# A change to a kernel

A Trainium2 kernel in raw Bass. Each change is traced through the code before it is run; then its result is given, and at the end why.

## The inputs

From the reference program:

~~~python
D_MODEL = 1024
BATCH = 1
SEQ = 512
DEPTH = 1
DEC_BATCH = 8
DEC_SEQ = 8
PAST_LEN = 4096
PAGE_SIZE = 128
RET_HEADS = 4
RET_DK = 128
RET_DV = 128
GLA_HEADS = 4
GLA_DK = 64
GLA_DV = 128
GLA_GATE_RANK = 16
GLA_GATE_NORM = 16.0
CHUNK = 64
ROPE_BASE = 10000.0
N_EXPERTS = 64
TOP_K = 8
N_GROUPS = 8
TOPK_GROUPS = 4
EXPERT_FF = 256
SHARED_FF = 256
ROUTED_SCALE = 2.5
MOE_BLOCK = 128
EPS = 1e-6
RET_QK_W = RET_HEADS * RET_DK
RET_V_W = RET_HEADS * RET_DV
GLA_QK_W = GLA_HEADS * GLA_DK
GLA_V_W = GLA_HEADS * GLA_DV
MIX_W = RET_V_W + GLA_V_W
IN_WIDTHS = (RET_QK_W, RET_QK_W, RET_V_W, RET_V_W,
             GLA_QK_W, GLA_QK_W, GLA_V_W, GLA_V_W, GLA_GATE_RANK)
IN_W = sum(IN_WIDTHS)
IN_SPLITS = tuple(int(s) for s in np.cumsum(IN_WIDTHS)[:-1])
kernel_name = "hybrid_retention_gla_moe_step"
_drawn_inputs = setup_inputs
def setup_inputs(seed: int = 0) -> dict:
    key = jax.random.key(seed)
    ks = jax.random.split(key, 32)
    f32 = jnp.float32
    def nrm(k, shape, scale):
        return jax.random.normal(k, shape, f32) * scale
    L = DEPTH
    D = D_MODEL
    return {
        "x_prompt": nrm(ks[0], (BATCH, SEQ, D), 1.0),
        "x_sample": nrm(ks[1], (DEC_BATCH, DEC_SEQ, D), 1.0),
        "state_ret": nrm(ks[2], (L, DEC_BATCH, RET_HEADS, RET_DK, RET_DV), 0.5),
        "state_gla": nrm(ks[3], (L, DEC_BATCH, GLA_HEADS, GLA_DK, GLA_DV), 1.0),
        "c_prompt": nrm(ks[4], (BATCH, D), 1.0),
        "c_sample": nrm(ks[5], (DEC_BATCH, D), 1.0),
        "w_ada": nrm(ks[6], (L, D, 6 * D), 0.2 * D ** -0.5),
        "b_ada": nrm(ks[7], (L, 6 * D), 0.02),
        "norm_pre_mix": 1.0 + nrm(ks[8], (L, D), 0.05),
        "norm_post_mix": 1.0 + nrm(ks[9], (L, D), 0.05),
        "norm_pre_ffn": 1.0 + nrm(ks[10], (L, D), 0.05),
        "norm_post_ffn": 1.0 + nrm(ks[11], (L, D), 0.05),
        "w_in": nrm(ks[12], (L, D, IN_W), D ** -0.5),
        "gla_gate_up": nrm(ks[13], (L, GLA_GATE_RANK, GLA_QK_W), GLA_GATE_RANK ** -0.5),
        "gla_gate_bias": nrm(ks[14], (L, GLA_QK_W), 0.1),
        "ret_norm_w": 1.0 + nrm(ks[15], (L, RET_HEADS, RET_DV), 0.05),
        "ret_norm_b": nrm(ks[16], (L, RET_HEADS, RET_DV), 0.02),
        "gla_norm_w": 1.0 + nrm(ks[17], (L, GLA_HEADS, GLA_DV), 0.05),
        "w_out": nrm(ks[18], (L, MIX_W, D), MIX_W ** -0.5),
        "w_router": nrm(ks[19], (L, D, N_EXPERTS), D ** -0.5),
        "router_bias": nrm(ks[20], (L, N_EXPERTS), 0.01),
        "w_exp_gate": nrm(ks[21], (L, N_EXPERTS, D, EXPERT_FF), D ** -0.5),
        "w_exp_up": nrm(ks[22], (L, N_EXPERTS, D, EXPERT_FF), D ** -0.5),
        "w_exp_down": nrm(ks[23], (L, N_EXPERTS, EXPERT_FF, D), EXPERT_FF ** -0.5),
        "w_sh_gate": nrm(ks[24], (L, D, SHARED_FF), D ** -0.5),
        "w_sh_up": nrm(ks[25], (L, D, SHARED_FF), D ** -0.5),
        "w_sh_down": nrm(ks[26], (L, SHARED_FF, D), SHARED_FF ** -0.5),
    }
def setup_inputs(seed=0):
    import zlib
    import numpy as np
    out = dict(_drawn_inputs(seed))
    spreads = {}
    factors = {'norm_post_mix': 6.328,
     'norm_pre_ffn': 2.808,
     'norm_post_ffn': 8.0,
     'ret_norm_w': 6.888,
     'ret_norm_b': 8.0,
     'gla_norm_w': 5.802}
    for name, (base, spread) in spreads.items():
        noise = np.random.default_rng([zlib.crc32(name.encode()), seed]).standard_normal(out[name].shape)
        drawn = base * np.exp(spread * noise) if base else spread * noise
        out[name] = jnp.asarray(drawn.astype(out[name].dtype))
    for name, factor in factors.items():
        out[name] = (out[name] * factor).astype(out[name].dtype)
    return out
~~~

## The kernel

This version passes the check below. Parts that the changes do not touch are left out, as marked.

~~~python
import concourse.bass as bass
from concourse import mybir
from concourse.alu_op_type import AluOpType as ALU
from contextlib import ExitStack
import numpy as np
F32 = mybir.dt.float32
F32R = mybir.dt.float32r
BF16 = mybir.dt.bfloat16
I32 = mybir.dt.int32
U32 = mybir.dt.uint32
ACT = mybir.ActivationFunctionType
AX = mybir.AxisListType
P = 128
D = 1024
KT = D // P
SEQ, SB, SS = 512, 8, 8
NS = SB * SS
N = SEQ + NS
PT = SEQ // P
NT = PT + 1
ROWS = [P] * PT + [NS]
H, DK, GK, DV, RANK = 4, 128, 64, 128, 16
HP = H // 2
CH = 64
NCH = SEQ // CH
RET_W, GK_W = H * DK, H * GK
# ... lines 27 to 31 left out
C_GA = C_GG + RET_W
IN_W = C_GA + RANK
# ... lines 34 to 39 left out
NCOND = 1 + SB
CG = 32
# ... lines 42 to 51 left out
AHEAD = 5
GATHER_AHEAD = 4
SPLIT = 7
PARTS = ((0, 4), (4, SPLIT))
XQ = 128
INFO = 6
# ... lines 58 to 71 left out
CONST_W = _width
FIRST_W = _consts["ones"][0]
MOD0 = CONST_W
PROJ0 = MOD0 + 6 * D
WORK0 = PROJ0 + NT * IN_W
HT0 = WORK0 + 10752
# ... lines 78 to 112 left out
    half = DK // 2
# ... lines 114 to 129 left out
    put("selp", np.tile(np.eye(CG)[:, [0] * P], (4, 1)))
# ... lines 131 to 138 left out
def hybrid_step(nc, x_prompt, x_sample, state_ret, state_gla, c_prompt, c_sample, w_ada, b_ada, norm_pre_mix,
# ... lines 140 to 143 left out
    with ctx:
# ... lines 145 to 148 left out
        def over_arena(name, at, shape, dt=F32R):
            with nc.sbuf_tensor(name + "_from", [P, at], F32), nc.sbuf_tensor(name, shape, dt) as t:
                return t
        GW = 300
        NG = IN_W // GW
# ... lines 154 to 160 left out
        down_lo = over_arena("down_lo", MOD0 + FK * D, [P, FK, D])
        actT_hi = over_arena("actT_hi", MOD0 + 2 * FK * D, [P, 2, FK, T])
        actT_lo = over_arena("actT_lo", MOD0 + 2 * FK * D + 2 * FK * T, [P, 2, FK, T])
        gu_hi = [over_arena(f"gu_hi{n}", at, [P, 2, SPLIT, FF]) for n, at in enumerate((WORK0 + W_COLS[0] + W_COLS[1], HT0))]
        gu_lo = [over_arena(f"gu_lo{n}", at, [P, 2, KT, FF]) for n, at in enumerate(GU_AT)]
        w_gu = [over_arena(f"w_gu{n}", at, [P, 2, KT, FF], F32) for n, at in enumerate(GU_AT)]
        POS0 = PROJ0 + 10 * D
# ... lines 168 to 175 left out
        def region(at, *dims, rows=P, start=0):
            n = int(np.prod(dims))
            v = arena[start:start + rows, at:at + n]
            if len(dims) == 2:
                return v.rearrange("p (a b) -> p a b", a=dims[0])
            if len(dims) == 3:
                return v.rearrange("p (a b c) -> p a b c", a=dims[0], b=dims[1])
            if len(dims) == 4:
                return v.rearrange("p (a b c d) -> p a b c d", a=dims[0], b=dims[1], c=dims[2])
            return v
        def K(name, rows=P):
            o, n = _consts[name]
            return arena[0:rows, o:o + n]
        ident = K("ident")
        proj = region(PROJ0, NT, IN_W)
        hT = region(HT0, KT, N)
        cond = region(_consts["dret"][0] + D, D, rows=NCOND)
        NC1 = KT // 2
        w_mod1 = [region(PROJ0 + n * KT * 512, KT, 512) for n in range(3)]
        xT = region(PROJ0 + 3 * KT * 512, KT, N)
        mod1 = [region(PROJ0 + 3 * KT * 512 + KT * N + n * 512, 512) for n in range(2)]
        assert 3 * KT * 512 + KT * N + 2 * 512 <= NT * IN_W
# ... lines 198 to 209 stand in the diff
        x_pair = region(HT0, 2, D)
        assert WORK0 + 3 * KT * GW == WORK0 + 7200 and 4800 + D <= 6 * D and KT * (SEQ + 2 * NS) == 5 * D
        x_buf = region(WORK0 + 8192, 2, D)
        w_in_buf = region(WORK0, KT, GW)
# ... lines 214 to 218 left out
        sq_junk2 = region(PROJ0 + 6 * D, D)
        bc2_tmp = region(PROJ0 + 5 * D, D)
# ... lines 221 to 228 left out
        rot = region(WORK0 + 8192, 4, 2 * H * 64)
        qkT = region(HT0, 2 * H, N)
        pr = region(WORK0 + 2048, 2, 1280)
        PR_OFF = [0, 512, 896, 1152]
        pr_s = region(WORK0 + 4608, NS, rows=NS)
        qm_r = region(WORK0 + 4672, SB, NS)
        qg_r = region(WORK0 + 5184, NS)
        v_by_seq = region(WORK0 + 5248, SB, DV, rows=NS)
        ret_out = region(WORK0 + 6272, H, DV)
        gated = [region(at, 2, GK_W) for at in (WORK0, WORK0 + 512, WORK0 + 1024, WORK0 + 1536, WORK0 + 10240)]
        glT = region(WORK0 + 2560, 3, HP, P)
        p_gla = region(WORK0 + 3328, H, P)
        s_gla = region(WORK0 + 3840, NCH + 1, HP, DV)
        z_buf = region(WORK0 + 6784, NT, GK_W)
        ex = region(WORK0 + 6784, 4, GK_W)
        softplus = region(WORK0 + 8064, NT, GK_W)
# ... lines 245 to 264 left out
        def small(*dims, rows=P):
            at = small_at[0]
# ... lines 267 to 306 left out
        ps = ctx.enter_context(nc.psum_tensor("ps", [P, 8, 512], F32))
        xT_ps = ps[:, 4:6, :].rearrange("p b (q n) -> p (b q) n", n=XQ)[:, :, 0:T]
        s_const = sem("consts_in")
        s_cond = sem("cond_in")
        s_rows = sem("rows_first_sample_rows_and_gla_state_in")
        s_small = sem("small_in")
        s_wada = [sem(f"w_ada_in{n}") for n in range(4)]
        s_ada = sem("w_ada_used")
# ... lines 315 to 319 left out
        s_fold = sem("mod_folded")
# ... lines 321 to 329 left out
        s_wlo = sem("w_in_low_ready")
# ... lines 331 to 336 left out
        s_pj_ev = sem("proj_prompt_ready")
        s_pjh = sem("proj_sample_half_ready")
        s_pjs = sem("proj_sample_ready")
# ... lines 340 to 448 left out
        D_BANK, END_BANK = 7, 1
# ... lines 450 to 461 left out
        @block.sync
        def _(sp):
# ... lines 464 to 469 stand in the diff
                sp.dma_start(w_in_buf, win[:, :, bass.ds(g * GW, GW)]).then_inc(s_win, 16)
            for t in range(2):
                sp.dma_start(x_tile[t], tok_rows(x_prompt, x_sample, t)).then_inc(s_x[t], 16)
            sp.dma_start(x_pair, x_prompt[0, 2 * P:4 * P, :].rearrange("(t p) d -> p t d", p=P)).then_inc(s_fx, 16)
            sp.dma_start(x_tile[PT][0:NS], tok_rows(x_prompt, x_sample, PT)).then_inc(s_rows, 16)
            sp.dma_start(first_rows.rearrange("p a k -> p (a k)"), norm_pre_mix[:, :]).then_inc(s_rows, 16)
            load_mod1(0)
            win = w_in[0].rearrange("(k p) n -> p k n", p=P)
            load_win(0)
# ... lines 479 to 482 left out
            sp.wait_ge(s_wlo, 1)
            load_win(1)
# ... lines 485 to 513 stand in the diff
            mod_row = mod_rows.rearrange("(g c r) n -> g r c n", g=2, c=4)
            mod_all = mod_rows.rearrange("(c r) n -> r c n", c=8)
            def load_w_out(k, n, s):
                sp.dma_start(w_out_buf[:, k:k + n], w_out[0, k * P:(k + n) * P].rearrange("(k p) n -> p k n", p=P)).then_inc(s, 16)
# ... lines 518 to 548 stand in the diff
            sp.wait_ge(s_mst, 16)
            sp.dma_start(bc2[:, 0:2].rearrange("p a (c n) -> p (a c) n", n=512), mod_row[0, 0:1].broadcast_to([P, 4, 512])).then_inc(s_bc2, 16)
            for i in range(14, 16):
                load_mod2(i)
# ... lines 553 to 559 left out
            store_mod2(1)
# ... lines 561 to 563 left out
            sp.dma_start(bc2[:, 2].rearrange("p (c n) -> p c n", n=512), mod_row[1, 0:1, 0:2].broadcast_to([P, 2, 512])).then_inc(s_bc2, 16)
# ... lines 565 to 573 left out
            for n, w in enumerate((w_sh_gate, w_sh_up)):
                sp.dma_start(w_sh[:, :, n * FF:(n + 1) * FF],
                             w[0].rearrange("(p k) f -> p k f", k=KT)).then_inc(s_rows, 16)
            sp.dma_start(w_sh_down_buf, w_sh_down[0].rearrange("(p k) d -> p k d", k=FK)).then_inc(s_rows, 16)
            sp.wait_ge(s_mt, 6)
            for b in range(SB):
                sp.dma_start(bc2_sample[b * SS:(b + 1) * SS].rearrange("p a (c n) -> p (a c) n", n=512),
                             mod_all[1 + b:2 + b, 0:6].broadcast_to([SS, 6, 512])).then_inc(s_bcg, 16)
# ... lines 582 to 628 left out
            sp.dma_start(bcg2[0].rearrange("p (c n) -> p c n", n=512), mod_row[1, 0:1, 2:4].broadcast_to([P, 2, 512])).then_inc(s_bcg, 16)
            for b in range(SB):
                sp.dma_start(bcg2[1][b * SS:(b + 1) * SS].rearrange("p (c n) -> p c n", n=512),
                             mod_row[1, 1 + b:2 + b, 2:4].broadcast_to([SS, 2, 512])).then_inc(s_bcg, 16)
            last = last_turn(sp)
# ... lines 634 to 638 left out
            def rank_rows(to, first, k, t):
                sp.dma_start(to[0:ROWS[t], 0:k], by_rank[t * P:t * P + ROWS[t], first:first + k]).then_inc(s_yb[t], 16)
            load_down(last * U + RING, RING, True)
            sp.wait_ge(s_free, last * U + 2)
            for t in range(2):
                sp.wait_ge(s_gu, last * U + (t + 1))
                rank_rows(ranks_low[t], 0, 4, t)
            load_down(last * U + 3, 3, True)
            for t in range(2, NT):
                if t == 2:
                    sp.wait_ge(s_gu, last * U + 3)
# ... lines 650 to 652 left out
            sp.wait_ge(s_gu, last * U + 4)
            for rows, buf in kept(N, shared):
                sp.dma_start(buf, rows).then_inc(s_bcg, 16)
            sp.wait_ge(s_free, last * U + 4)
            sp.wait_ge(s_dlo, last * U + 3)
# ... lines 658 to 660 left out
            sp.wait_ge(s_y, last * U + U)
# ... lines 662 to 673 left out
        def _(g):
            steps = [0]
            def step(ins):
                steps[0] += 1
                ins.then_inc(s_g, 1)
                g.wait_ge(s_g, steps[0])
# ... lines 680 to 734 left out
            last = last_turn(g)
# ... lines 736 to 739 left out
            g.wait_ge(s_ys[U - 1], 16 * last + 16)
# ... lines 741 to 746 left out
        def _(a):
            steps = [0]
            def step(ins):
                steps[0] += 1
                ins.then_inc(s_a, 1)
                a.wait_ge(s_a, steps[0])
# ... lines 753 to 757 left out
            a.sem_inc(s_pj_ev, PT)
# ... lines 759 to 761 left out
            def square(t):
# ... lines 763 to 767 left out
                else:
                    a.wait_ge(s_rows, 32)
# ... lines 770 to 772 left out
            def xT_first_half(t):
                R = ROWS[t]
                a.wait_ge(s_tr, 2 * t + 1)
                a.activation(xT[:, 0:4, t * P:t * P + R], ps[:, 2 * (t % 2)].rearrange("p (k r) -> p k r", k=4)[:, :, 0:R],
                             ACT.Copy).then_inc(s_hT, 1)
# ... lines 778 to 782 left out
            def hT_high_part(c):
                a.wait_ge(s_fold, c + 1)
                if c == 0:
                    a.wait_ge(s_hT, NT)
                    a.wait_ge(s_hTl, NT)
                for k in (2 * c, 2 * c + 1):
# ... lines 789 to 796 stand in the diff
            for t in range(2, NT):
# ... lines 798 to 806 stand in the diff
                    a.activation(proj[0:ROWS[t], t, bass.ds(g * GW, GW)], ps[0:ROWS[t], t, 0:GW],
                                 ACT.Copy).then_inc(s_pj_ev, 1)
            high_part(1, 1)
            projected(0)
            with a.Fori(1, NG // 2) as i:
# ... lines 812 to 814 left out
            projected(NG - 1)
# ... lines 816 to 973 left out
            def gate_up_high(j, b, part, turns):
# ... lines 975 to 977 left out
                ks = slice(*PARTS[part])
                a.activation(gu_hi[b % RING][:, :, ks], w_gu[b % U][:, :, ks], ACT.Copy).then_inc(s_ghi, 1)
# ... lines 980 to 1024 left out
            last = last_turn(a)
            with a.Fori(0, last) as i:
                turn(i, False)
            turn(last, True)
# ... lines 1029 to 1034 left out
        def _(v):
            steps = [0]
            def step(ins):
                steps[0] += 1
                ins.then_inc(s_v, 1)
                v.wait_ge(s_v, steps[0])
            def mark(ins, s, k):
                ins.then_inc(s, 1)
                v.wait_ge(s, k)
# ... lines 1044 to 1052 left out
            def mod1_fold(c):
                ks = slice(2 * c, 2 * c + 2)
                cols = ps[:, 7, P + c * 4 * NCOND:P + (c + 1) * 4 * NCOND].rearrange("p (a k c) -> p a k c", a=2, k=2)
                def wide(n):
                    return first_rows[:, n, ks].unsqueeze(2).broadcast_to([P, 2, NCOND])
                v.wait_ge(s_mod_T, c + 1)
# ... lines 1059 to 1072 stand in the diff
                h4 = h.rearrange("p k (b s) -> p k b s", b=SB)
                by_token = [a[:, ks, 1:NCOND].unsqueeze(3).broadcast_to([P, 2, SB, SS]) for a in (scale1, shift1)]
                step(v.tensor_tensor(h4, h4, by_token[0], ALU.mult))
                step(v.tensor_tensor(h4, h4, by_token[1], ALU.add))
                step(v.tensor_copy(hT_sample[:, ks, 0:NS], h))
                v.tensor_tensor(hT_sample[:, ks, NS:2 * NS], h, hT_sample[:, ks, 0:NS].bitcast(F32), ALU.subtract).then_inc(s_hTl, 1)
            def low_part(g, b):
                v.wait_ge(s_whi, g + 1)
                v.tensor_tensor(w_lo[b][:, :, :], w_in_buf, w_hi[b][:, :, :].bitcast(F32), ALU.subtract).then_inc(s_wlo, 1)
            def sample_projected(g):
# ... lines 1083 to 1086 left out
                v.tensor_tensor(to, to, ps[NS:2 * NS, PT, 0:GW], ALU.add).then_inc(s_pjs, 1)
            v.sem_inc(s_pjs, 1)
            step(v.memset(condT_wide, 0.0))
            v.wait_ge(s_cT, 1)
            v.tensor_copy(condT_wide[:, :, 0:NCOND], ps[:, 7, 0:KT * NCOND].rearrange("p (k c) -> p k c", k=KT)).then_inc(s_cTs, 1)
            step(v.tensor_copy(condT[:, :, :], ps[:, 7, 0:KT * NCOND].rearrange("p (k c) -> p k c", k=KT)))
# ... lines 1093 to 1096 left out
                x_scaled(t)
            xT_second_half(PT - 1)
            xT_second_half(PT)
# ... lines 1100 to 1119 stand in the diff
                lo, hi = qk[:, :, 0], qk[:, :, 1]
                c = K("cos", R)[:, t * 64:(t + 1) * 64].unsqueeze(1).broadcast_to([R, 2 * H, 64])
                s = K("sin", R)[:, t * 64:(t + 1) * 64].unsqueeze(1).broadcast_to([R, 2 * H, 64])
# ... lines 1123 to 1125 left out
                step(v.tensor_tensor(lo, r4[0], r4[1], ALU.subtract))
                mark(v.tensor_tensor(hi, r4[2], r4[3], ALU.add), s_rot, t + 1)
            with v.Fori(0, 2) as i:
# ... lines 1129 to 1137 stand in the diff
                    rotate(g - 6)
            for g in range(NG - 2, NG):
                sample_projected(g)
            v.wait_ge(s_pj_ev, (NG + 1) * PT)
            v.wait_ge(s_pjs, NG + 1)
            v.wait_ge(s_small, 16 * 4)
            for t in range(NT):
# ... lines 1145 to 1147 left out
                kp = K("kpow", R)[:, t * H:(t + 1) * H].unsqueeze(2).broadcast_to([R, H, DK])
                mark(v.tensor_tensor(kk, kk, kp, ALU.mult), s_ks, t + 1)
            v.wait_ge(s_gat, 1)
            step(v.tensor_copy(gaT[:, 0:SEQ], ps[0:RANK, 7, 0:SEQ]))
            mark(v.tensor_copy(gaT[:, SEQ:N], ps[0:RANK, 6, 0:NS]), s_gate, 1)
            def gate_logits():
                bias = gate_bias[:, :].unsqueeze(1).broadcast_to([P, 2, GK_W])
# ... lines 1155 to 1159 left out
            def log_gates():
                v.wait_ge(s_l, 2)
                for part in ((slice(0, P), slice(0, PT)), (slice(0, NS), PT)):
                    v.scalar_tensor_tensor(out=ls_buf[part], in0=z_buf[part], scalar=0.0, in1=softplus[part],
                                           op0=ALU.min, op1=ALU.subtract).then_inc(s_ls, 1)
            def gate_qk(t):
# ... lines 1166 to 1172 left out
                mark(v.tensor_tensor(k, k, ex[0:R, 1], ALU.mult), s_gm, t + 1)
# ... lines 1174 to 1243 left out
            def state_step(i):
                h, half = i // 2, i % 2
                rows, hp = slice((h % 2) * GK, (h % 2 + 1) * GK), h // 2
                st = s0_gla[rows, half * 4:half * 4 + 4, hp, :]
                step(v.tensor_tensor(st, st, dec_s[rows, hp, half * 4:half * 4 + 4].unsqueeze(2).broadcast_to([GK, 4, DV]), ALU.mult))
                v.wait_ge(s_gkv, i + 1)
                mark(v.tensor_tensor(st, st, ps[rows, GKV_BANK[i]].rearrange("p (b v) -> p b v", b=4), ALU.add), s_gkve, i + 1)
# ... lines 1251 to 1253 left out
            for t in range(NT):
# ... lines 1255 to 1257 left out
                if t == PT:
                    v.wait_ge(s_gte, 2 * NT)
                    for hp in range(HP):
                        mark(v.tensor_tensor(qm_g[:, hp], glT[:, 2, hp, 0:NS].unsqueeze(1).broadcast_to([P, SB, NS]),
                                             K("seq_cols").rearrange("p (b n) -> p b n", b=SB), ALU.mult), s_qm, hp + 1)
                v.wait_ge(s_gs, t + 1)
                m = K("maskg", P) if t < PT else K("maskg_s", NS)
                for odd in range(2):
                    o = v.tensor_tensor(p_gla[0:R, odd:H:2, 0:R],
                                        ps[0:R, GS_BANK[odd]].rearrange("p (h r) -> p h r", h=H)[:, odd:H:2, 0:R],
                                        m.unsqueeze(1).broadcast_to([R, HP, R]), ALU.mult)
                    if odd:
                        mark(o, s_gp, t + 1)
# ... lines 1271 to 1274 left out
                if t < PT:
                    v.wait_ge(s_kv, t + 1)
                    for c in range(2):
                        n = 2 * t + c
                        for hp in range(HP):
                            o = v.scalar_tensor_tensor(
# ... lines 1281 to 1292 stand in the diff
            v.wait_ge(s_go, PT + H)
            step(v.memset(taken[:, PT, :], 0.0))
# ... lines 1295 to 1297 left out
            for c, name in enumerate(("tok_high", "tok_low")):
                step(v.tensor_copy(inf[:, 0:E, :, c], K(name).unsqueeze(1).broadcast_to([P, E, NT])))
# ... lines 1300 to 1302 left out
            def residual(t):
# ... lines 1304 to 1313 left out
                else:
                    for half in range(2):
                        c = slice(half * 512, half * 512 + 512)
                        step(v.scalar_tensor_tensor(out=x1[0:R, t, c], in0=ps[half * NS:(half + 1) * NS, half], scalar=rstd[0:R, 1, t:t + 1],
                                                    in1=rows[0:R, 0, c], op0=ALU.mult, op1=ALU.mult))
                mark(v.tensor_tensor(x1[0:R, t], x1[0:R, t], x_buf[0:R, t % 2], ALU.add), s_x1, t + 1)
# ... lines 1320 to 1433 left out
            def slot_info(j, b):
                v.wait_ge(s_info, j + 1)
                at = INFO * j if isinstance(j, int) else j * INFO
                v.tensor_copy(slot_info_kept[0:T, bass.ds(at, INFO)], ps[0:T, 7, 0:INFO]).then_inc(s_kept, 1)
# ... lines 1438 to 1440 left out
            def row_and_weight(j, b):
                v.wait_ge(s_idx, j + 1)
                at = INFO * j if isinstance(j, int) else j * INFO
                v.tensor_reduce(slot_w[0:T, b:b + 1], slot_info_kept[0:T, bass.ds(at + 3, 3)], AX.X, ALU.add).then_inc(s_wt, 1)
# ... lines 1445 to 1458 left out
            def gate_up_low(j, b, part):
                v.wait_ge(s_ghi, j * 2 + (part + 1))
                ks = slice(*PARTS[part])
# ... lines 1462 to 1489 left out
            def turn(i, is_last):
                for b in range(U):
                    if not is_last or b + AHEAD < U:
                        at = slot_at(i * U + (b + AHEAD))
# ... lines 1494 to 1534 left out
            last = last_turn(v)
# ... lines 1536 to 1547 left out
        def _(pe):
            pe.wait_ge(s_const, 16)
            pe.wait_ge(s_silu, 1)
            for k in range(KT):
                o = pe.transpose(ps[:, 7, k * NCOND:(k + 1) * NCOND], cond[:, k * P:(k + 1) * P], ident[0:NCOND, 0:NCOND])
            o.then_inc(s_cT, 1)
            pe.wait_ge(s_cTs, 1)
            def mod1_product(c):
                pe.wait_ge(s_wada[c], 16)
                if c >= 2:
                    pe.wait_ge(s_mod_ev, c - 1)
                for k in range(KT):
                    q = k % 4
                    o = pe.matmul(ps[q * CG:(q + 1) * CG, 5 + c % 2], condT_wide[:, k, :], w_mod1[c % 3][:, k], start=(k < 4), stop=(k >= 4))
                o.then_inc(s_mod, 1)
            def mod1_columns(c):
                pe.wait_ge(s_mod_ev, c + 1)
                for m in range(4):
                    at = P + (c * 4 + m) * NCOND
                    o = pe.matmul(ps[:, 7, at:at + NCOND], mod1[c % 2][:, m * P:(m + 1) * P], K("sum4")[:, 0:NCOND], start=True, stop=True)
                o.then_inc(s_mod_T, 1)
# ... lines 1569 to 1578 left out
            def x_tile_transposed(t):
                R = ROWS[t]
                pe.wait_ge(s_h, t + 1)
                for half in range(2):
                    if t >= 2:
                        pe.wait_ge((s_hT, s_hTl)[half], t - 1)
                    for k in range(4):
# ... lines 1586 to 1593 stand in the diff
                        cols = slice(t * P, (t + 1) * P)
                        for n, (x, w) in enumerate(((hT_hi, w_hi[0]), (hT_hi, w_lo[0]), (hT_lo, w_hi[0]))):
                            o = pe.matmul(ps[:, t, 0:GW], x[:, k, cols], w[:, k], start=(k == 0 and n == 0), stop=(k == KT - 1 and n == 2))
                        if k == KT - 1:
                            o.then_inc(s_pj, 1)
# ... lines 1599 to 1605 stand in the diff
                    pe.wait_ge(s_pjs, g + 1)
                    for k in range(KT):
                        for n, w in enumerate((w_hi[b], w_lo[b])):
                            o = pe.matmul(ps[:, t, 0:GW], hT_sample[:, k], w[:, k], start=(k == 0 and n == 0), stop=(k == KT - 1 and n == 1))
                    o.then_inc(s_pj, 1)
                    return
                pe.wait_ge(s_pj_ev, g * PT + (t + 1))
                cols = slice(t * P, t * P + ROWS[t])
                for k in range(KT):
                    for n, (x, w) in enumerate(((hT_hi, w_hi[b]), (hT_hi, w_lo[b]), (hT_lo, w_hi[b]))):
# ... lines 1616 to 1661 stand in the diff
            for t in range(NT):
                pe.wait_ge(s_rot, t + 1)
                transpose_rows(lambda k: proj[0:ROWS[t], t, k * P:(k + 1) * P], t, 0, s_rtr, s_qkT, 4)
            for t in range(NT):
                bank, at = (7, t * P) if t < PT else (6, 0)
                o = pe.transpose(ps[0:RANK, bank, at:at + ROWS[t]], proj[0:ROWS[t], t, C_GA:C_GA + RANK], ident[0:ROWS[t], 0:ROWS[t]])
# ... lines 1668 to 1670 left out
            def gate_products():
                pe.wait_ge(s_gate, 1)
                for t in range(NT):
                    bank, at = (6 + t // 2, t % 2 * GK_W) if t < PT else (END_BANK, 0)
                    o = pe.matmul(ps[0:ROWS[t], bank, at:at + GK_W], gaT[:, t * P:t * P + ROWS[t]], gate_up[:, :], start=True, stop=True)
                    if t % 2 or t == PT:
                        o.then_inc(s_z, 1)
            def decay_products(t):
# ... lines 1679 to 1685 left out
                pe.matmul(d[:, 0:GK_W], K("gmid" + sfx, R), ls, start=True, stop=True)
                pe.matmul(d[:, GK_W:2 * GK_W], K("gcum" + sfx, R), ls, start=True, stop=True)
                pe.matmul(end[0:R, 0:GK_W], K("gend" + sfx, R), ls, start=True, stop=True)
                nc_ = 2 if t < PT else SB
                for hp in range(HP):
                    o = pe.matmul(end[:, GK_W + hp * nc_:GK_W + (hp + 1) * nc_], ls[:, hp * P:(hp + 1) * P],
                                  K("chunk" + sfx, R), start=True, stop=True)
                o.then_inc(s_gx, 1)
            for h in range(H):
# ... lines 1695 to 1705 left out
                pe.matmul(ps[0:NS, 2, DV:DV + NS], qkT[:, 2 * h + 1, SEQ:N], qkT[:, 2 * h, SEQ:N], start=True, stop=True).then_inc(s_rsc, 1)
# ... lines 1707 to 1718 left out
                for I in range(PT):
                    for J in range(I + 1):
                        at = PR_OFF[J] + (I - J) * P
# ... lines 1722 to 1761 left out
                        o = pe.transpose(ps[:, 3 + n, w * P:w * P + R], src[:, n * P:(n + 1) * P], ident[0:R, 0:R])
                    o.then_inc(s_gt, 1)
# ... lines 1764 to 1770 stand in the diff
                for h in range(H):
                    rows, hp = slice((h % 2) * GK, (h % 2 + 1) * GK), h // 2
                    o = pe.matmul(ps[0:R, GS_BANK[h % 2], h * P:h * P + R], glT[rows, 1, hp, 0:R], glT[rows, 0, hp, 0:R], start=True, stop=True)
                o.then_inc(s_gs, 1)
                if t < PT:
                    if t:
                        pe.wait_ge(s_sg, 2 * t)
                    for c in range(2):
                        crow = slice(c * CH, (c + 1) * CH)
                        if c:
                            o.then_inc(s_rowtile, 1)
                            mod_piece()
                            pe.wait_ge(s_rowtile, t + 1)
                        for h in range(H):
                            at = (c * HP + h // 2) * DV
                            o = pe.matmul(ps[h % 2 * GK:(h % 2 + 1) * GK, 6, at:at + DV], gated[t][crow, 1, h * GK:(h + 1) * GK],
# ... lines 1787 to 1797 stand in the diff
                if t:
                    pe.wait_ge(s_goe, t)
# ... lines 1800 to 1803 left out
                if t == PT:
# ... lines 1805 to 1808 left out
                    for b in range(SB):
                        for h in range(H):
                            rows, hp = slice((h % 2) * GK, (h % 2 + 1) * GK), h // 2
# ... lines 1812 to 1815 left out
                for h in range(H):
                    rows, hp = slice((h % 2) * GK, (h % 2 + 1) * GK), h // 2
# ... lines 1818 to 1829 left out
            def out_half(t, half):
                if half == 0:
                    pe.wait_ge(s_mte, 2 * t + 2)
                    if t == 1:
                        pe.wait_ge(s_fold, NC1 + 2)
# ... lines 1835 to 1935 left out
            state_mm(7)
            out_sample()
# ... lines 1938 to 1944 stand in the diff
            pe.wait_ge(s_h2T, 8)
            router(3)
# ... lines 1947 to 1957 left out
            for t in range(NT):
                for u in range(t):
                    pe.matmul(ps[:, 4, t * E:(t + 1) * E], K("ones"), taken[:, u], start=(u == 0), stop=False)
                pe.matmul(ps[:, 4, t * E:(t + 1) * E], K("before"), taken[:, t], start=(t == 0), stop=True)
            for t in range(NT):
                o = pe.matmul(ps[0:E, 4, NT * E:NT * E + 1], taken[:, t], K("ones")[:, 0:1], start=(t == 0), stop=(t == NT - 1))
# ... lines 1964 to 1966 left out
            pe.matmul(ps[0:E, 7, 300:301], K("upto", E), blocks_e[:, 1:2], start=True, stop=True).then_inc(s_pos, 1)
# ... lines 1968 to 1970 left out
            pe.matmul(ps[0:1, 7, 0:P], K("ones", E)[:, 0:1], in_reach, start=True, stop=True)
            pe.matmul(ps[0:1, 7, P:2 * P], blocks_e[:, 1:2], in_reach, start=True, stop=True)
            pe.matmul(ps[0:1, 7, 2 * P:2 * P + 1], blocks_e[:, 1:2], K("ones", E)[:, 0:1], start=True, stop=True).then_inc(s_pos, 1)
# ... lines 1974 to 2049 left out
            last = last_turn(pe)
# ... lines 2051 to 2053 left out
def kernel(**inputs):
# ... lines 2055 to 2064 left out
    first = [inputs["b_ada"][0, 0:D], inputs["b_ada"][0, D:2 * D], inputs["norm_pre_mix"][0]]
# ... lines 2066 to 2083 left out
~~~

## The check

Each version is built for the chip and then run in the instruction-level simulator with its race detector on. The run must end, and the outputs must be finite and agree with the reference within bounds. A version can fail by a data race, a semaphore race, a deadlock, NaN or inf, wrong values, a read of memory that it has not written, or a refusal by the build. The simulator fills memory that was never written with NaN and refuses most reads of bytes that still belong to an earlier tile.

## Change 1, to the kernel above

~~~diff
--- before.py
+++ after.py
@@ -198,12 +198,13 @@
         first_rows = region(_consts["dret_s"][0], 3, KT)
         scale1 = region(_consts["dret_s"][0] + 3 * KT, KT, NCOND)
         shift1 = region(_consts["dret_s"][0] + 3 * KT + KT * NCOND, KT, NCOND)
-        w_mod2 = [region(at, 4, 512) for at in (MOD0 + 2 * D, MOD0 + 4 * D, HT0, HT0 + 4 * N)]
-        mod2 = region(MOD0, 2, 512)
-        mod2_bias = region(MOD0 + D, 2, 512)
+        w_mod2_early = [region(PROJ0 + t * IN_W + IN_W - 4 * 512, 4, 512) for t in range(4)]
+        w_mod2 = [region(at, 4, 512) for at in (MOD0 + D, MOD0 + 3 * D, HT0, HT0 + 4 * N)]
+        mod2 = region(MOD0 + 5 * D, 2, 512)
+        mod2_bias = [region(WORK0 + 7200, 512), region(MOD0, 512)]
         OUT_ORDER, OUT_LAST = (0, 1, 4, 5, 6, 7, 2, 3), 2
-        MOD2_BANK = 2
-        MOD2_TURNS = (3, 3, 2, 4, 4)
+        MOD2_BANK = (5, 2)
+        MOD2_GROUPS = (3, 4)
         condT = sb("condT", [P, KT, NCOND])
         condT_wide = region(WORK0 + 10752 - KT * CG, KT, CG)
         x_tile = [region(at, D) for at in (WORK0 + 7200, WORK0 + 7200 + D, HT0, HT0 + D, MOD0 + 5 * D)]
@@ -464,6 +465,16 @@
             sp.dma_start(cond[0:1, :], c_prompt[:, :]).then_inc(s_cond, 16)
             sp.dma_start(cond[1:NCOND, :], c_sample[:, :]).then_inc(s_cond, 16)
             sp.dma_start(arena[:, 0:FIRST_W], consts[:, 0:FIRST_W]).then_inc(s_const, 16)
+            def load_mod2(i):
+                if i >= 4:
+                    sp.wait_ge(s_ada, i - 3)
+                g, k = i // KT, i % KT
+                sp.dma_start((w_mod2_early, w_mod2)[g][i % 4].rearrange("p c n -> p (c n)"),
+                             w_ada[0, k * P:(k + 1) * P, 2 * D + g * 2 * D:4 * D + g * 2 * D]).then_inc(s_wada[i % 4], 16)
+            def load_mod2_bias(g):
+                for c in range(4):
+                    sp.dma_start(mod2_bias[g][c * CG:c * CG + 1], b_ada[0:1, 2 * D:6 * D].rearrange("a (g c n) -> a g c n", g=2, c=4)[:, g, c])\
+                        .then_inc(s_rows, 16)
             def load_mod1(c):
                 sp.dma_start(w_mod1[c % 3].rearrange("p k n -> p (k n)"), w_ada_first[c]).then_inc(s_wada[c], 16)
             def load_win(g):
@@ -485,29 +496,36 @@
             sp.wait_ge(s_ss, NT)
             sp.wait_ge(s_hT, NT + KT)
             sp.wait_ge(s_hTl, NT + 2 * NC1)
+            sp.wait_ge(s_wlo, 2)
+            load_win(2)
             sp.dma_start(arena[:, FIRST_W:CONST_W], consts[:, FIRST_W:CONST_W]).then_inc(s_const, 16)
             sp.dma_start(gate_up[:, :], gla_gate_up[0]).then_inc(s_small, 16)
             sp.dma_start(gate_bias[:, :], gla_gate_bias[0:1, :].broadcast_to([P, GK_W])).then_inc(s_small, 16)
             sp.dma_start(w_router_buf[:, :, :], w_router[0].rearrange("(p k) e -> p k e", k=KT)).then_inc(s_small, 16)
             sp.dma_start(r_bias[:, :], router_bias[0:1, :].broadcast_to([P, E])).then_inc(s_small, 16)
-            with sp.Fori(2, NG) as g:
+            sp.wait_ge(s_pj_ev, 2 * PT)
+            sp.wait_ge(s_pjs, 2)
+            load_mod2(0)
+            load_mod2(1)
+            for g, c, w in ((0, 0, norm_post_mix), (1, 0, norm_pre_ffn), (1, 2, norm_post_ffn)):
+                for half in range(2):
+                    sp.dma_start(mod2[(c + half) * CG:(c + half + 1) * CG, g], w[0:1, half * 512:half * 512 + 512].broadcast_to([CG, 512]))\
+                        .then_inc(s_rows, 16)
+            load_mod2_bias(0)
+            sp.wait_ge(s_wlo, 3)
+            load_win(3)
+            load_mod2(2)
+            load_mod2(3)
+            sp.wait_ge(s_wlo, 4)
+            load_win(4)
+            for i in range(4, KT):
+                load_mod2(i)
+            with sp.Fori(5, NG) as g:
                 sp.wait_ge(s_wlo, g)
                 load_win(g)
             sp.wait_ge(s_pj, NG * NT)
             sp.dma_start(s0_ret, state_ret[0].rearrange("b h d v -> d b h v")).then_inc(s_st, 16)
-            for c in range(4):
-                sp.dma_start(mod2_bias[c * CG:c * CG + 1], b_ada[0:1, 2 * D:6 * D].rearrange("a (g c n) -> a g c n", g=2, c=4)[:, :, c])\
-                    .then_inc(s_rows, 16)
-            for g, c, w in ((0, 0, norm_post_mix), (1, 0, norm_pre_ffn), (1, 2, norm_post_ffn)):
-                for half in range(2):
-                    sp.dma_start(mod2[(c + half) * CG:(c + half + 1) * CG, g], w[0:1, half * 512:half * 512 + 512].broadcast_to([CG, 512]))\
-                        .then_inc(s_rows, 16)
-            def load_mod2(i):
-                if i >= 4:
-                    sp.wait_ge(s_ada, i - 3)
-                g, k = i // KT, i % KT
-                sp.dma_start(w_mod2[i % 4].rearrange("p c n -> p (c n)"),
-                             w_ada[0, k * P:(k + 1) * P, 2 * D + g * 2 * D:4 * D + g * 2 * D]).then_inc(s_wada[i % 4], 16)
+            load_mod2_bias(1)
             def store_mod2(g):
                 sp.wait_ge(s_fold, NC1 + 1 + g)
                 sp.dma_start(mod_rows[g * P:(g + 1) * P, :], mod2[:, g]).then_inc(s_mst, 16)
@@ -518,31 +536,29 @@
             def store_ret_state(h):
                 sp.wait_ge(s_rkve, 2 * h + 2)
                 sp.dma_start(ret_s[0, :, h].rearrange("b d v -> d b v"), s0_ret[:, :, h, :]).then_inc(s_out, 16)
-            load_mod2(0)
-            load_mod2(1)
+            load_mod2(8)
+            load_mod2(9)
+            store_mod2(0)
             for h in range(H):
                 sp.dma_start(s0_gla[(h % 2) * GK:(h % 2 + 1) * GK, :, h // 2, :],
                              state_gla[0, :, h].rearrange("b d v -> d b v")).then_inc(s_rows, 16)
             store_ret_state(0)
             sp.wait_ge(s_ro, 2)
             sp.wait_ge(s_rso, 4)
-            load_mod2(2)
+            load_mod2(10)
             for h in range(1, H - 1):
                 store_ret_state(h)
             sp.wait_ge(s_ro, H)
             sp.wait_ge(s_rso, 2 * H)
-            load_mod2(3)
+            load_mod2(11)
             sp.wait_ge(s_rste, 1)
             sp.dma_start(ret_p[0, 0].rearrange("h d v -> d h v"), ret_out).then_inc(s_st, 16)
             store_ret_state(H - 1)
             for n, w in enumerate((ret_norm_w, ret_norm_b, gla_norm_w)):
                 sp.dma_start(head_w[:, n], w.rearrange("a h v -> a (h v)").broadcast_to([P, RET_W])).then_inc(s_small, 16)
-            for i in range(4, 12):
-                load_mod2(i)
             sp.wait_ge(s_st, 16 * 2)
             sp.wait_ge(s_gm, NT)
             load_w_out(6, 2, s_wout)
-            store_mod2(0)
             for i in range(12, 14):
                 load_mod2(i)
             sp.wait_ge(s_out, 16 * H)
@@ -789,8 +805,8 @@
                     a.activation(hT_hi[:, k, 0:SEQ], xT[:, k, 0:SEQ], ACT.Identity, scale=scale1[:, k, 0:1], bias=shift1[:, k, 0:1]).then_inc(s_hT, 1)
             square(0)
             square(1)
+            xT_first_half(0)
             square(2)
-            xT_first_half(0)
             square(3)
             xT_first_half(1)
             square(4)
@@ -798,9 +814,9 @@
                 xT_first_half(t)
             for c in range(NC1):
                 mod1_rows(c)
-                hT_high_part(c)
                 if c == 0:
                     high_part(0, 0)
+                hT_high_part(c)
             def projected(g):
                 for t in range(PT):
                     a.wait_ge(s_pj, g * NT + (t + 1))
@@ -1059,14 +1075,15 @@
                 step(v.tensor_tensor(scale1[:, ks], cols[:, 1], wide(1), ALU.add))
                 step(v.tensor_tensor(shift1[:, ks], cols[:, 0], wide(0), ALU.add))
                 mark(v.scalar_tensor_tensor(out=scale1[:, ks], in0=scale1[:, ks], scalar=1.0, in1=wide(2), op0=ALU.add, op1=ALU.mult), s_fold, c + 1)
-            def hT_low_part(c):
-                ks = slice(2 * c, 2 * c + 2)
+            def hT_whole_part(c):
                 if c == 0:
                     v.wait_ge(s_hT, NT)
                     v.wait_ge(s_hTl, NT)
                 for k in (2 * c, 2 * c + 1):
                     o = v.tensor_scalar(hT_full[:, k], xT[:, k, 0:SEQ], scale1[:, k, 0:1], shift1[:, k, 0:1], ALU.mult, ALU.add)
                 step(o)
+            def hT_low_part(c):
+                ks = slice(2 * c, 2 * c + 2)
                 v.wait_ge(s_hT, NT + 2 * c + 2)
                 v.tensor_tensor(hT_lo[:, ks], hT_full[:, ks], hT_hi[:, ks, 0:SEQ].bitcast(F32), ALU.subtract).then_inc(s_hTl, 1)
                 h = xT[:, ks, SEQ:N]
@@ -1100,20 +1117,20 @@
             v.wait_ge(s_rows, 32)
             for c in range(NC1):
                 mod1_fold(c)
-                hT_low_part(c)
+                hT_whole_part(c)
                 if c == 0:
                     low_part(0, 0)
+                hT_low_part(c)
             low_part(1, 1)
-            v.wait_ge(s_const, 32)
             def mod_fold(g):
                 v.wait_ge(s_mod, NC1 + g + 1)
-                v.wait_ge(s_rows, 16 * (12 + H))
+                v.wait_ge(s_rows, 16 * (12, 16 + H)[g])
                 first, last = slice(0, 2 * CG), slice(2 * CG, P)
-                step(v.scalar_tensor_tensor(out=mod2[first, g], in0=ps[first, MOD2_BANK], scalar=float(g), in1=mod2[first, g], op0=ALU.add, op1=ALU.mult))
+                step(v.scalar_tensor_tensor(out=mod2[first, g], in0=ps[first, MOD2_BANK[g]], scalar=float(g), in1=mod2[first, g], op0=ALU.add, op1=ALU.mult))
                 if g == 0:
-                    mark(v.tensor_copy(mod2[last, g], ps[last, MOD2_BANK]), s_fold, NC1 + 1)
+                    mark(v.tensor_copy(mod2[last, g], ps[last, MOD2_BANK[g]]), s_fold, NC1 + 1)
                 else:
-                    mark(v.scalar_tensor_tensor(out=mod2[last, g], in0=ps[last, MOD2_BANK], scalar=0.0, in1=mod2[last, g], op0=ALU.add, op1=ALU.mult), s_fold, NC1 + 2)
+                    mark(v.scalar_tensor_tensor(out=mod2[last, g], in0=ps[last, MOD2_BANK[g]], scalar=0.0, in1=mod2[last, g], op0=ALU.add, op1=ALU.mult), s_fold, NC1 + 2)
             def rotate(t):
                 R = ROWS[t]
                 qk = proj[0:R, t, 0:2 * RET_W].rearrange("p (h c d) -> p h c d", h=2 * H, c=2)
@@ -1129,9 +1146,12 @@
                 for b in range(2):
                     sample_projected(i * 2 + b)
                     low_part(i * 2 + (b + 2), b)
+            v.wait_ge(s_const, 32)
             for g in range(6, NG):
                 sample_projected(g - 2)
                 low_part(g, g % 2)
+                if g == 6:
+                    mod_fold(0)
                 if g - 6 < NT:
                     v.wait_ge(s_pj_ev, (1 + (2 * RET_W - 1) // GW + 1) * PT)
                     v.wait_ge(s_pjs, 1 + (2 * RET_W - 1) // GW + 1)
@@ -1281,12 +1301,11 @@
                                 out=s_gla[:, n + 1, hp], in0=s_gla[:, n, hp], scalar=dec[:, hp, n:n + 1],
                                 in1=ps[:, 6, (c * HP + hp) * DV:(c * HP + hp + 1) * DV], op0=ALU.mult, op1=ALU.add)
                         mark(o, s_sg, n + 1)
-                    if t == 2:
-                        mod_fold(0)
+                    if t == PT - 1:
+                        mod_fold(1)
                     centre(t + 1)
                 if t:
                     heads(t - 1)
-            mod_fold(1)
             head_squares(PT)
             v_of_state(0)
             heads(PT)
@@ -1586,8 +1605,8 @@
                         kk = 4 * half + k
                         o = pe.transpose(ps[:, 2 * (t % 2) + half, k * P:k * P + R], x_tile[t][0:R, kk * P:(kk + 1) * P], ident[0:R, 0:R])
                     o.then_inc(s_tr, 1)
-            def project_first(c):
-                for k in (2 * c, 2 * c + 1):
+            def project_first(c, ks):
+                for k in ks:
                     pe.wait_ge(s_hT, NT + 2 * c + 2)
                     pe.wait_ge(s_hTl, NT + 2 * c + 1)
                     for t in range(PT):
@@ -1599,7 +1618,7 @@
                     pe.wait_ge(s_hTl, NT + 2 * c + 2)
                     for n, w in enumerate((w_hi[0], w_lo[0])):
                         o = pe.matmul(ps[:, PT, 0:GW], hT_sample[:, k], w[:, k], start=(k == 0 and n == 0), stop=(k == KT - 1 and n == 1))
-                if c == NC1 - 1:
+                if k == KT - 1:
                     o.then_inc(s_pj, 1)
             def project(g, b, t):
                 if t == PT:
@@ -1616,46 +1635,49 @@
                         o = pe.matmul(ps[0:ROWS[t], t, 0:GW], x[:, k, cols], w[:, k],
                                       start=(k == 0 and n == 0), stop=(k == KT - 1 and n == 2))
                 o.then_inc(s_pj, 1)
-            for t in range(NT):
+            for t in range(3):
                 x_tile_transposed(t)
             mod1_product(0)
+            for t in range(3, NT):
+                x_tile_transposed(t)
             mod1_columns(0)
-            mod1_product(1)
             pe.wait_ge(s_wlo, 1)
-            mod1_columns(1)
-            project_first(0)
-            mod1_product(2)
-            mod1_columns(2)
-            project_first(1)
-            mod1_product(3)
-            mod1_columns(3)
-            project_first(2)
-            project_first(3)
+            for c in range(NC1):
+                if c + 1 < NC1:
+                    mod1_product(c + 1)
+                project_first(c, (2 * c,))
+                if c + 1 < NC1:
+                    mod1_columns(c + 1)
+                project_first(c, (2 * c + 1,))
             pe.wait_ge(s_wlo, 2)
             for t in range(NT):
                 project(1, 1, t)
-            with pe.Fori(1, NG // 2) as i:
-                for b in range(2):
-                    pe.wait_ge(s_wlo, 2 * i + b + 1)
-                    for t in range(NT):
-                        project(2 * i + b, b, t)
             mod_pieces = [0]
             def mod_piece():
                 i = mod_pieces[0]
                 mod_pieces[0] += 1
                 g, k = i // KT, i % KT
                 pe.wait_ge(s_wada[i % 4], 16 * (i // 4 + 2))
-                if i == KT:
-                    pe.wait_ge(s_fold, NC1 + 1)
                 for c in range(4):
-                    o = pe.matmul(ps[c * CG:c * CG + NCOND, MOD2_BANK], condT[:, k, :], w_mod2[i % 4][:, c], start=(k == 0), stop=False)
+                    o = pe.matmul(ps[c * CG:c * CG + NCOND, MOD2_BANK[g]], condT[:, k, :], (w_mod2_early, w_mod2)[g][i % 4][:, c], start=(k == 0), stop=False)
                 o.then_inc(s_ada, 1)
                 if k == KT - 1:
-                    pe.wait_ge(s_rows, 16 * (12 + H))
+                    pe.wait_ge(s_rows, 16 * (12, 16 + H)[g])
                     for c in range(4):
-                        o = pe.matmul(ps[c * CG:c * CG + NCOND, MOD2_BANK], K("selp")[c * CG:c * CG + 1, 0:NCOND], mod2_bias[c * CG:c * CG + 1, g],
+                        o = pe.matmul(ps[c * CG:c * CG + NCOND, MOD2_BANK[g]], K("selp")[c * CG:c * CG + 1, 0:NCOND], mod2_bias[g][c * CG:c * CG + 1],
                                       start=False, stop=True)
                     o.then_inc(s_mod, 1)
+            for g in range(2, 6):
+                pe.wait_ge(s_wlo, g + 1)
+                for t in range(NT):
+                    project(g, g % 2, t)
+                    if g in MOD2_GROUPS and t < PT:
+                        mod_piece()
+            with pe.Fori(3, NG // 2) as i:
+                for b in range(2):
+                    pe.wait_ge(s_wlo, 2 * i + b + 1)
+                    for t in range(NT):
+                        project(2 * i + b, b, t)
             pe.wait_ge(s_const, 32)
             pe.wait_ge(s_pj_ev, (NG + 1) * PT)
             pe.wait_ge(s_pjs, NG + 1)
@@ -1764,7 +1786,8 @@
             gla_transposed(0)
             for t in range(NT):
                 R = ROWS[t]
-                mod_piece()
+                if t < PT:
+                    mod_piece()
                 pe.wait_ge(s_gte, 2 * t + 2)
                 if t:
                     pe.wait_ge(s_gp, t)
@@ -1787,11 +1810,6 @@
                                           proj[crow, t, C_GV + h * DV:C_GV + (h + 1) * DV], start=True, stop=True)
                     o.then_inc(s_kv, 1)
                     gla_transposed(t + 1)
-                    for c in range(MOD2_TURNS[t] - 2):
-                        mod_piece()
-                else:
-                    for n in range(MOD2_TURNS[t] - 1):
-                        mod_piece()
                 pe.wait_ge(s_gp, t + 1)
                 if t == PT:
                     mixed_transposed(0)
@@ -1938,7 +1956,7 @@
             router(1)
             pe.wait_ge(s_gkve, 2 * H)
             h2_transposed(2)
-            pe.wait_ge(s_rows, 16 * (15 + H))
+            pe.wait_ge(s_rows, 16 * (19 + H))
             shared_gate_up(0)
             router(2)
             h2_transposed(3)
~~~

### Trace

1. Hunks, in order.
- Regions: adds `w_mod2_early` over `proj` rows 0..3, moves `w_mod2`, `mod2` and `mod2_bias`, and makes `MOD2_BANK` (5, 2).
- sync: loads for w_ada group 0, norm rows and bias 0 move among the w_in loads; bias 1 loads after `s_pj`; loads 8..11 and `store_mod2(0)` move.
- scalar: `xT_first_half(0)` precedes `square(2)`; `high_part(0, 0)` precedes `hT_high_part(0)`.
- vector: the hT part is split, the `s_const` wait moves, `mod_fold(0)` goes to g == 6 and `mod_fold(1)` to t == 3, and `s_rows` counts change.
- tensor: transposes split around `mod1_product(0)`, `project_first` by k, pieces in groups 3 and 4, two pieces per GLA tile for t < 4, and one `s_rows` wait of 19+H.

2. Early buffers. IN_W = 3600, so buffer t covers PROJ0 + 3600t + 1552 to 3600t + 3600. The last ends at 14400, where row 4 begins. Do projections overwrite them? Groups 0..4 write columns 0..1499. Group 5 writes 1500..1799, but its evacuation waits `s_pj` of group 5, after pieces 0..7 in tensor order. Matmuls complete in program order, so this closes.

3. Who used those bytes before? `w_mod1` is 0..12287 and `xT` 12288..16895 relative to PROJ0. The sync queue has waited `s_hT` for NT + KT and `s_hTl` for NT + 2*NC1, so xT reads are done. `s_pj_ev >= 8` is the initial 4 plus group 0, which follows `mod1_product(3)`. Both readers are ordered.

4. Slot counts. `s_wada[n]` holds 16 from mod1. Piece 0 waits 32, piece 4 waits 48, piece 8 waits 64 and piece 12 waits 80, matching one load each. Load 4 waits `s_ada >= 1`, load 7 waits 4, load 8 waits 5. No slot is rewritten before its piece, nor can a wait be met by a later load.

5. Queue cycle in the projections? Sync issues `load_win(3)`, loads 2 and 3, `load_win(4)` after `s_wlo` 4, then load 4 on piece 0. Piece 0 needs group 3, hence `s_wlo` 4 and window 3, already issued. Window 5 waits load 7, thus `s_ada` 4, the end of group 3's prompt tiles. Group 3, t=3 needs `s_pj_ev` 16, evacuation of group 2. Vector's `low_part(5)` waits for window 5, while `sample_projected(2)` and `(3)` precede it. Scalar's loop body is left out; the printed lines show no cycle.

6. `s_rows`. Two early DMAs, six norm rows and four bias rows give 12, matching `mod_fold(0)` and piece 7. Four more biases and H = 4 state loads give 20 = 16+H. Three shared-weight loads give 23 = 19+H. Could bias 1 satisfy the 192 wait? It issues after `s_pj` 60, which needs vector's later `low_part` calls, so no. Shared weights follow `store_mod2(1)`, behind both 320 waits. Any `s_rows` wait in omitted code cannot be seen.

7. Moved small buffers. `mod2` at MOD0+5120..6143 replaces x_tile[4], whose transposes are long finished. The assertion's `KT * (SEQ + 2 * NS) == 5 * D` suggests the hT parts end at MOD0+5120. `mod2_bias[0]` at WORK0+7200..7711 lies beyond the three 2400-column weight arrays, below `rot` at 8192, and `z_buf` comes later. Bias 1 and `w_mod2[0]`, `[1]` take MOD0..511, 1024..3071 and 3072..5119, disjoint and loaded after all projections. Exact `w_hi` placement is left out.

8. Bank 5. Projections hold banks 0..4. The earlier bank 5 reader is released by `s_mod_ev`, on which `mod1_columns(3)` waits 4. `mod_fold(0)` reads all 128 partitions, while pieces write only nine per quadrant. Are the others unwritten? `mod1_product(0)` and `(2)` wrote all 32 rows of each quadrant and 512 columns there, so the reads are finite. The next bank 5 writers come after `s_rot`, and `rotate(0)` follows the fold on vector. No collision.

9. Bank 2, group 1: its first `start` now comes at GLA t=0, where group 0 used to start. The dropped `s_fold` wait guarded sharing one bank, which no longer happens. Bias matmuls of row tile c write only quadrant c. The `s_rowtile` wait still follows the piece.

10. GLA pieces: two each for t=0..3 give 8..15. `mod_fold(1)` at t=3 follows the `s_kv` wait, and piece 15 precedes that `s_kv` increment on tensor. Piece 12 at t=2 needs load 12, behind `s_gm` NT. Whether `gate_qk(4)` precedes tile work is in omitted lines; five separate `gated` buffers fit doing all beforehand. Loads 14 and 15 need `s_out`, `s_mst` and `s_ada` 12; all come before t=3.

11. First stage. Transposing tile 2 needs `xT_first_half(0)`, now early, and the tile 0 transpose that this waits for does not need `square(2)`. Product 0's own wait is only for its DMA. `low_part(0,0)` needs `s_whi` 1, now before `hT_high_part(0)`, which needs fold 1, done by then. `project_first(0,(0,))` needs `s_hT` NT+2 and `s_hTl` NT+2, both reachable. `mod1_columns(2)` follows `project_first(1,(2,))`, whose `s_hTl` wait covers fold 1's bank 7 reads. Product c+1 follows columns c, so `mod1` reuse and banks 5 and 6 keep order. `s_pj` for the sample tile fires once, at k = 7.

12. Constants. Piece 7 reads `K("selp")` in group 4, before `pe.wait_ge(s_const, 32)`. The `s_rows` wait does not count the second constants DMA, which raises `s_const`. No wait for `s_const` 32 stands ahead of it on tensor, and vector's own wait comes after `low_part(5)`. The read is safe if `selp` lies below `FIRST_W`, the offset of `ones`. The layout is left out. `ident` and `sum4` must be in that first part, and tensor waits 16 at its start. Were `selp` in the second part, that wait for 16 would not cover it.

13. Weighing. Printed lines give balanced counts, disjoint regions and no cycle. The riskiest new access is the early `selp` read, closed by `pe.wait_ge(s_const, 16)` if `selp` is in the first part; next is load 12's dependence on `s_gm`. With no printed fault, a pass is the forecast, and a data race over `selp` the leading alternative.

Verdict before the run: it passes the check (chance of passing: 66 in 100).

### Result

The version passed the check. It also gave the right result on a Trainium2 chip.

## Why change 1 passed

A near version deadlocked:

~~~text
DeadlockException: Deadlock detected!
simulate(): machine quiescent with 18 timeline(s) still parked — deadlock:
  core 0 I-1740: parked on SemWait { wait: SyncWait { sync_type: semaphore, id: 124, ant_name: Some("w_in_high_ready"), wait_mode: sem_ge_reg, wait_value: None, wait_reg: Some("DVE_tmp_1737") }, receive_overhead_ns: 7 }
  core 0 I-3936: parked on SemWait { wait: SyncWait { sync_type: semaphore, id: 125, ant_name: Some("w_in_low_ready"), wait_mode: sem_ge_imm, wait_value: Some(3), wait_reg: None }, receive_overhead_ns: 12 }
[cut]
~~~

From that version to this one (the hunks that bear on the fault; 9 others are left out):

~~~diff
--- before.py
+++ after.py
@@ -497,4 +497,6 @@
             sp.wait_ge(s_hT, NT + KT)
             sp.wait_ge(s_hTl, NT + 2 * NC1)
+            sp.wait_ge(s_wlo, 2)
+            load_win(2)
             sp.dma_start(arena[:, FIRST_W:CONST_W], consts[:, FIRST_W:CONST_W]).then_inc(s_const, 16)
             sp.dma_start(gate_up[:, :], gla_gate_up[0]).then_inc(s_small, 16)
~~~

The easiest break is in the w_in windows. The old sync loop `with sp.Fori(2, NG) as g:` loaded windows 2 to 11. The new one is `with sp.Fori(5, NG) as g:`, so windows 2, 3 and 4 need loads of their own. Windows 3 and 4 have them after `sp.wait_ge(s_wlo, 3)` and `sp.wait_ge(s_wlo, 4)`. Window 2 has `sp.wait_ge(s_wlo, 2)` and `load_win(2)`.

The near version lacks that last pair. Its diff shows no other load of window 2. Sync then reaches `sp.wait_ge(s_wlo, 3)` before any further w_in load. The third `s_wlo` increment comes from `low_part(2, 0)`, which first waits for the high part of window 2. The message fits: I-1740 is parked on `w_in_high_ready` with a DVE register, and I-3936 on `w_in_low_ready` at 3. The message names no engine for I-3936; sync and tensor both have a wait at 3, so which it is stays unsettled.

Here `low_part(1, 1)` gives `s_wlo` 2 with only windows 0 and 1 loaded, so the load always issues. The rule comes from the code: a wait must not stand ahead, on its own queue, of the only load that lets it be met. The passing kernel was protected by loading window g after `s_wlo` g, from g = 2.

The trace in hindsight. Step 5 came nearest: it ran the queue cycle from window 3 on, but never named `load_win(2)`, nor did step 1, so the line that prevents the deadlock was not checked. Step 5 rested on left-out scalar loop lines, step 7 on the unseen `w_hi` placement, step 10 on the place of `gate_qk`, and step 12 on the constant layout. The passing run found no cycle through those waits. With the race detector on, it also reported no race on the early `K("selp")` read. The chip run shows a right result, not an ordering.

To carry over. When a load loop is split into hand-placed loads and a loop with a later start, list every index once, and check that no wait on that queue needs an index whose load is missing or issued behind it.
